# A change to a kernel

A Trainium2 kernel in raw Bass for eight cores. Each change is traced through the code before it is run; then its result is given, and at the end why.

## The inputs

From the reference program:

~~~python
D_MODEL = 1024
BATCH = 1
SEQ = 16384
DEPTH = 1
DEC_BATCH = 8
DEC_SEQ = 32
PAST_LEN = 4096
CHUNK = 64
MIX_WIDTH = D_MODEL
CONV_WIDTH = MIX_WIDTH // 2
CONV_HEADS = 8
CONV_K = 3
CONV_HIST = CONV_K - 1
POOL_WIDTH = MIX_WIDTH - CONV_WIDTH
POOL_WINDOWS = (2, 4, 8, 16)
POOL_GROUPS = len(POOL_WINDOWS)
POOL_GROUP = POOL_WIDTH // POOL_GROUPS
POOL_HIST = max(POOL_WINDOWS) - 1
IN_COLS = 3 * CONV_WIDTH + POOL_WIDTH
D_FF = 4 * D_MODEL
PLE_DIM = 256
EPS = 1e-6
kernel_name = "hybrid_conv_pool_streaming_encoder_step"
def setup_inputs(seed: int = 0) -> dict:
    key = jax.random.key(seed)
    ks = jax.random.split(key, 24)
    f32 = jnp.float32
    nrm = lambda k, s, sc: jax.random.normal(k, s, f32) * sc
    gain = lambda k, s: 1.0 + 0.05 * jax.random.normal(k, s, f32)
    return {
        "x_prompt": nrm(ks[0], (BATCH, SEQ, D_MODEL), 1.0),
        "x_sample": nrm(ks[1], (DEC_BATCH, DEC_SEQ, D_MODEL), 1.0),
        "state_conv": nrm(ks[2], (DEPTH, DEC_BATCH, CONV_HIST, CONV_WIDTH), 1.0),
        "state_pool": nrm(ks[3], (DEPTH, DEC_BATCH, POOL_HIST, POOL_WIDTH), 1.0),
        "p_prompt": nrm(ks[4], (DEPTH, BATCH, SEQ, PLE_DIM), 1.0),
        "p_sample": nrm(ks[5], (DEPTH, DEC_BATCH, DEC_SEQ, PLE_DIM), 1.0),
        "g_mix": gain(ks[6], (DEPTH, D_MODEL)),
        "w_in": nrm(ks[7], (DEPTH, D_MODEL, IN_COLS), D_MODEL ** -0.5),
        "w_conv": nrm(ks[8], (DEPTH, CONV_K, CONV_WIDTH), CONV_K ** -0.5),
        "w_pool": nrm(ks[9], (DEPTH, POOL_GROUPS, POOL_GROUP, POOL_GROUP), POOL_GROUP ** -0.5),
        "pool_scale": gain(ks[10], (DEPTH, POOL_WIDTH)),
        "w_out": nrm(ks[11], (DEPTH, MIX_WIDTH, D_MODEL), MIX_WIDTH ** -0.5),
        "g_mlp": gain(ks[12], (DEPTH, D_MODEL)),
        "w_up": nrm(ks[13], (DEPTH, D_MODEL, D_FF), D_MODEL ** -0.5),
        "w_down": nrm(ks[14], (DEPTH, D_FF, D_MODEL), D_FF ** -0.5),
        "g_ple": gain(ks[15], (DEPTH, D_MODEL)),
        "w_ple": nrm(ks[16], (DEPTH, PLE_DIM, D_MODEL), PLE_DIM ** -0.5),
        "w_ple_gate": nrm(ks[17], (DEPTH, D_MODEL, D_MODEL), D_MODEL ** -0.5),
        "g_final": gain(ks[18], (D_MODEL,)),
    }
~~~

## The kernel

This version passes the check below. Parts that the changes do not touch are left out, as marked.

~~~python
import contextlib
import numpy as np
import concourse.bass as bass
import concourse.mybir as mybir
from concourse.bass_utils import run_bass_kernel_spmd
F32 = mybir.dt.float32
BF16 = mybir.dt.bfloat16
AF = mybir.ActivationFunctionType
ALU = mybir.AluOpType
NCORES = 8
D = 1024
KD = 8
NPT = 2048
NSAMP = 32
NTOK = NPT + NSAMP
NHALO = 16
NT = 5
TS = (416, 416, 416, 416, 416)
OFF = tuple(sum(TS[:t]) for t in range(NT + 1))
assert OFF[NT] == NTOK
TW0 = TS[0] + NHALO
TM = max(TS)
L = NT - 1
LASTP = TS[L] - NSAMP
DFF = 4096
NB = 8
FB = DFF // NB
NI4 = D // 256
EPS = 1e-6
WINDOWS = (2, 4, 8, 16)
ARENA_BYTES = 212736
ZORDER = [("u", 0), ("u", 1), ("u", 2), ("u", 3), ("v", 0), ("v", 1), ("c", 0), ("c", 1), ("b", 0), ("b", 1),
          ("v", 2), ("v", 3), ("c", 2), ("c", 3), ("b", 2), ("b", 3)]
ZBASE = {"b": 0, "c": 512, "v": 1024, "u": 1536}
CHUNK_COLS = tuple(ZBASE[kind] + 128 * c for kind, c in ZORDER[::2])
NCST = 16 + 64 + 68 + 32
TREE_ON_POOL = (
# ... lines 38 to 43 left out
TREE_S_ON_POOL = {(0, 0), (2, 0), (2, 1), (2, 2), (3, 0), (3, 1), (3, 2), (3, 3)}
MS = (352, 352, 344, 344, 344, 344)
NM = len(MS)
MO = tuple(sum(MS[:m]) for m in range(NM + 1))
MM = max(MS)
PAIRS = NM // 2
assert MO[NM] == NTOK
NORMS = ((0, 0), (1, 0), (2, 0), (3, 0), (4, 0), (0, 1), (1, 1), (2, 1), (3, 1), (4, 1), (5, 1),
         (0, 2), (1, 2), (0, 3), (1, 3), (2, 2), (3, 2), (2, 3), (4, 2), (5, 2), (3, 3), (4, 3))
NI = {tg: m for m, tg in enumerate(NORMS)}
SECOND = {(5, 2), (4, 3)}
BEFORE = {m: max(i for i in range(m) if (NORMS[i] in SECOND) == (tg in SECOND)) if tg not in ((0, 0), (5, 2)) else 0 for tg, m in NI.items()}
GATES_IN = ((), (0, 1), (2,))
GATES_AT = 14
LM = NM - 1
UPS = [(p, c, h) for p in range(PAIRS) for ss in ([(0, 1), *((q,) for q in range(2, 8))] if p == 0 else [(q,) for q in range(8)])
       for h in range(2) for q in ss for c in range(4 * q, 4 * q + 4)]
UI = {u: i for i, u in enumerate(UPS)}
UPP = len(UPS) // PAIRS
M1, M2, M6, M5, M7, M3, M4 = range(7)
DORD = [(i, j) for i in range(D // 256) for j in range(7)]
DORD.remove((1, M1))
DORD.insert(2, (1, M1))
DI = {ij: n for n, ij in enumerate(DORD)}
XDONE = 28 * PAIRS
class Seen:
    def __init__(self, h):
        self.h, self.top = h, {}
    def wait_ge(self, sem, n):
        if self.top.get(sem, 0) < n:
            self.top[sem] = n
            self.h.wait_ge(sem, n)
class Bump:
    def __init__(self, base, limit):
        self.p = base
        self.limit = limit
    def take(self, nbytes):
        nbytes = (nbytes + 31) // 32 * 32
        o = self.p
        self.p += nbytes
        assert self.p <= self.limit, ("SBUF arena overflow", self.p, self.limit)
        return o
class Ctx:
    pass
def build_program():
    nc = bass.Bass("TRN2", target_bir_lowering=False)
    stack = contextlib.ExitStack()
    def din(name, shape):
        return nc.dram_tensor(name, list(shape), F32, kind="ExternalInput").ap()
    def dout(name, shape):
        return nc.dram_tensor(name, list(shape), F32, kind="ExternalOutput").ap()
    def sem(name):
        return stack.enter_context(nc.semaphore(name))
# ... lines 97 to 105 left out
    arena = stack.enter_context(nc.sbuf_tensor("arena", [128, ARENA_BYTES // 4], F32))
    PS = [stack.enter_context(nc.psum_tensor("ps%d" % i, [128, 512], F32)) for i in range(8)]
    ACCB = 6
    def vf32(off, n):
        return arena[:, off // 4: off // 4 + n]
    def vbf(off, n):
        return arena[:, off // 4: off // 4 + n // 2].bitcast(BF16)
    per = Bump(0, ARENA_BYTES)
    W = [TW0] + list(TS[1:])
    X = vf32(per.take(KD * (NHALO + NTOK) * 4), KD * (NHALO + NTOK)).rearrange("p (k n) -> p k n", k=KD)
# ... lines 116 to 122 left out
    RT = [vf32(per.take(TW0 * 4), TW0) for _ in range(4)]
    RM = [vf32(per.take(MM * 4), MM) for _ in range(4)]
# ... lines 125 to 127 left out
    RING = [vbf(win_o + 8192 * q, 4096) for q in range(4)]
    BT = 2 * 16 * MM
    T_o = per.take(6656 + 2 * KD * TW0)
    HA_o = (T_o + 6656, T_o)
    HZ = [vbf(HA_o[i], KD * W[i]).rearrange("p (k n) -> p k n", k=KD) for i in range(2)]
    SQ_o = per.take(KD * TM * 4)
    TMP = [vf32(per.take(MM * 4), MM) for _ in range(6)]
    assert per.p >= T_o + 3 * BT
    U_o = per.p
    def hm(m):
        return vbf(T_o + m % 2 * 2 * KD * MM, KD * MS[m]).rearrange("p (k n) -> p k n", k=KD)
    r = Bump(U_o, ARENA_BYTES)
    mix1_o = r.take(2 * KD * TM)
    CP, CS = Ctx(), Ctx()
    def piece(k, size, dt=4):
        o = r.take(k * size * dt)
        return (vf32(o, k * size) if dt == 4 else vbf(o, k * size)).rearrange("p (k n) -> p k n", k=k)
# ... lines 145 to 154 left out
    MIX = [vbf(o, KD * TM).rearrange("p (k n) -> p k n", k=KD) for o in (mix0_o, mix1_o)]
# ... lines 156 to 159 left out
    NS = [vbf(N_o + 4096 * i, 2048).rearrange("p (k n) -> p k n", k=16) for i in range(2)]
    wple = vbf(q.take(4096), 2048).rearrange("p (k n) -> p k n", k=2)
    PT = [vbf(q.take(4 * MM), 2 * MM).rearrange("p (k n) -> p k n", k=2) for _ in range(2)]
    R3 = [vf32(q.take(MM * 4), MM) for _ in range(2)]
    FH = [F_o[key] + 16 * MM for key in ((0, 0), (1, 0), (0, 1), (1, 1))]
    WG = [[vbf(o, 2048).rearrange("p (c k n) -> p c k n", c=2, k=KD) for o in os_] for os_ in (FH, [win_o + 4096 * i for i in range(4)])]
    TMG = [vf32(o + 4096, MM) for o in FH]
    def units(off, p):
        return vbf(off, 16 * MS[2 * p]).rearrange("p (k n) -> p k n", k=16)
    def FB_(p, par, half):
        return units(F_o[par, half], p)
    def TB(p, j):
        return FB_(p, 0, 1) if j == 3 else units(T_o + BT * {2: 0, 1: 1, 4: 2}[j], p)
    g = Bump(U_o, U_o + 4 * BT)
    HG = [vbf(o, KD * MM).rearrange("p (k n) -> p k n", k=KD) for o in (N_o, SQ_o, N_o, T_o, T_o + 2 * KD * MM, N_o)]
    SQA = vf32(SQ_o, KD * TM)
    SQ = SQA[:, 0:7 * TW0].rearrange("p (k n) -> p k n", k=7)
    SQB = vf32(g.take(KD * TM * 4), KD * TM)
    PT.append(vbf(g.take(4 * MM), 2 * MM).rearrange("p (k n) -> p k n", k=2))
    TMG_LAST = [vf32(g.take(MM * 4), MM) for _ in range(6)]
    def xt_(t, full=False):
        return X[:, :, 0 if full and t == 0 else NHALO + OFF[t]:NHALO + OFF[t] + TS[t]]
    def xs(t, k, full=False):
        return xt_(t, full)[:, k, :]
    def xm(m, k):
        return X[:, k, NHALO + MO[m]:NHALO + MO[m] + MS[m]]
    def xm4(m, half):
        return X[:, 4 * half:4 * half + 4, NHALO + MO[m]:NHALO + MO[m] + MS[m]]
    def width(t, g):
        return MS[t] if g else W[t]
    def tmg(m, d):
        b = TMG if m <= GATES_IN[2][-1] else TMG_LAST
        return b[(8 * m + d) % len(b)][:, 0:MS[m]], len(b)
    def scale_at(t, g):
        if g == 0:
            return RT[2 * (t % 2)]
        if g == 1:
            return RM[t % 4]
        if g == 2:
            return RT[t % 4]
        return R3[t % 2]
    def hg(m):
        return HG[m][:, :, 0:MS[m]]
    def sq_at(t, g):
        return SQB if (t, g) in SECOND else SQA
# ... lines 205 to 214 left out
    z_mm = {kind: sem("z_mm_" + kind) for kind in "uvcb"}
    pm_mm, o_mm, n_mm, u_mm, d_mm, g_mm = (sem(s + "_mm") for s in ("pm", "o", "n", "u", "d", "g"))
    sq0, sq0v, sq0a = sem("sq0"), sem("sq0v"), sem("sq0a")
    sq, nadd, nsum = sem("sq"), [sem("nadd0"), sem("nadd1")], sem("nsum")
# ... lines 219 to 235 left out
    BANK = {}
    def nth(p, i, j):
        return 28 * p + DI[i, j] + 1
    def tree_at(c, k):
        return c * (c + 1) // 2 + k
    def taken(kind, t, c):
        return [(z_ev[kind], 4 * t + c + 1)] + ([(z_ev_s[kind], c + 1)] if t == L else [])
    def tensor(h):
        pe = Seen(h)
        busy, kept, rot = [[] for _ in range(8)], {ACCB, ACCB + 1}, [0]
        def bank(name, evicted):
            while rot[0] % 8 in kept:
                rot[0] += 1
            b = rot[0] % 8
            rot[0] += 1
            for s, n in busy[b]:
                pe.wait_ge(s, n)
            busy[b] = evicted
            BANK[name] = b
            return PS[b]
        def z(t, i):
            kind, c = ZORDER[i]
            ps = bank(("z", t, kind, c), taken(kind, t, c))
            pe.wait_ge(win_in[i // 2], 16)
            for k in range(KD):
                pe.wait_ge(xg[t], k + 1 if (t, i) == (0, 0) else KD)
                m = h.matmul(ps[:, 0:W[t]], lhsT=win[:, i // 2, k, i % 2 * 128:i % 2 * 128 + 128], rhs=HZ[t % 2][:, k, 0:W[t]],
                             start=(k == 0), stop=(k == 7))
            m.then_inc(z_mm[kind], 1)
        def pm(t, c):
            ps = bank(("pm", t, c), [(pm_ev, 4 * t + c + 1)])
            pe.wait_ge(wpl_in, 16)
            pe.wait_ge(diff, 4 * t + c + 1)
            if t == 0:
                pe.wait_ge(fix, 2 * c + 2)
            n = LASTP if t == L else TS[t]
            m = h.matmul(ps[:, 0:n], lhsT=wpl[:, c, :], rhs=CP.dT[:, c, 0:n], start=True, stop=True)
            if t == L:
                pe.wait_ge(diff_s, c + 1)
                m = h.matmul(ps[:, LASTP:TS[t]], lhsT=wpl[:, c, :], rhs=CS.dT[:, c, :], start=True, stop=True)
            m.then_inc(pm_mm, 1)
        def o(t, d):
            ps = bank(("o", t, d), [(o_ev, 8 * t + d + 1)])
            pe.wait_ge(wout_in[d // 4], 16)
            pe.wait_ge(pm_ev, 4 * t + 4)
            pe.wait_ge(z_ev["b"], 4 * t + 4)
            if t == L:
                pe.wait_ge(z_ev_s["b"], 4)
            for i, k in enumerate((4, 5, 6, 7, 0, 1, 2, 3)):
                m = h.matmul(ps[:, 0:TS[t]], lhsT=wout[:, d // 4, k, (d % 4) * 128:(d % 4) * 128 + 128], rhs=MIX[t % 2][:, k, 0:TS[t]],
                             start=(i == 0), stop=(i == 7))
            m.then_inc(o_mm, 1)
        def total(t, g):
            m, n = NI[t, g], width(t, g)
            ps = bank(("n", t, g), [(y_done, 8 * t + 8)] if g == 3 else [(gh_done, KD * (t + 1))] if g == 2 and t >= 4 else [(ln, m + 1)])
            pe.wait_ge(ones_set, 1)
            pe.wait_ge(nsum, m)
            h.matmul(ps[:, 0:n], lhsT=ones, rhs=scale_at(t, g)[:, 0:n], start=True, stop=True).then_inc(n_mm, 1)
        def up(u):
            p, c, half = UPS[u]
            m, n = 2 * p + half, 16 * p + c // 4
            ps = bank(("u", u), [(relu, u + 1)])
            pe.wait_ge(ring_in[n % 4], 16 * (n // 4 + 1))
            w = RING[n % 4].rearrange("p (k n) -> p k n", k=KD)
            for k in range(KD):
                pe.wait_ge(h_done, KD * m + k + 1)
                mm = h.matmul(ps[:, 0:MS[m]], lhsT=w[:, k, c % 4 * 128:c % 4 * 128 + 128], rhs=hm(m)[:, k, :], start=(k == 0), stop=(k == 7))
            mm.then_inc(u_mm, 1)
# ... lines 304 to 341 left out
        def embed(m, d):
            ps = bank(("e", m, d), [(x_ev if m == LM and d >= 6 else g_mul, 8 * m + d + 1)])
            pe.wait_ge(ple_in, 16)
            pe.wait_ge(p_in[m], 16)
            for k in range(2):
                h.matmul(ps[:, 0:MS[m]], lhsT=wple[:, k, d * 128:(d + 1) * 128], rhs=PT[2 if m == LM else m % 2][:, k, 0:MS[m]], start=(k == 0), stop=(k == 1))
        def gate(m, d):
            embed(m, d)
            ps = bank(("g", m, d), [(g_sig, 8 * m + d + 1)])
            at = [p for p in range(PAIRS) if m in GATES_IN[p]]
            pe.wait_ge(gate_in[d // 2], 16 * (at[0] if at else PAIRS))
            w = WG[0 if at else 1][d // 2]
            for k in range(KD):
                pe.wait_ge(gh_done, KD * m + k + 1)
                mm = h.matmul(ps[:, 0:MS[m]], lhsT=w[:, d % 2, k, :], rhs=hg(m)[:, k, :], start=(k == 0), stop=(k == 7))
            mm.then_inc(g_mm, 1)
        def quarter(ps, q):
            a = (0, 2, 4, 6)[q]
            pe.wait_ge(ones_set, 1)
            pe.wait_ge(sq0a, q + 1)
            m = h.matmul(ps[:, 0:TW0], lhsT=ones, rhs=SQ[:, a, :], start=(q == 0), stop=(q == 3))
            if q == 3:
                m.then_inc(n_mm, 1)
        def warm(k, times):
            pe.wait_ge(xg[0], k + 1)
            for _ in range(times):
                h.matmul(PS[ACCB + 1][:, 0:TS[0]], lhsT=HZ[0][:, k, 0:128], rhs=HZ[0][:, k, 0:TS[0]], start=True, stop=True)
# ... lines 369 to 449 left out
        for k in range(KD):
# ... lines 451 to 456 left out
            m = h.matmul(ps[:, 0:MS[LM]], lhsT=ones, rhs=SQA[:, k * TM:k * TM + MS[LM]], start=(k == 0), stop=(k == 7))
        m.then_inc(n_mm, 1)
    def adder(e, h, t, g, half, part):
        m, n, sqs = NI[t, g], width(t, g), sq_at(t, g)
        base = 4 * half * TM
        if part < 2:
            w = (2 * n, n)[part]
            e.wait_ge(sq, 2 * m - 1 + half)
            e.wait_ge(nadd[half], 2 * (m - 1) + part)
            h.tensor_tensor(out=sqs[:, base:base + w], in0=sqs[:, base:base + w], in1=sqs[:, base + w:base + 2 * w], op=ALU.add).then_inc(nadd[half], 1)
            return
        e.wait_ge(nadd[0], 2 * m)
        e.wait_ge(nadd[1], 2 * m)
        if g == 0 and t >= 2:
            e.wait_ge(acc, 4 * (t - 1))
        if g == 1 and t >= 4:
            e.wait_ge(h_done, KD * (t - 3))
        if g == 2:
            e.wait_ge(z_ev["b"], 4 * NT)
            e.wait_ge(z_ev_s["b"], 4)
            e.wait_ge(gh_done, KD * (t - 3) if t >= 4 else 0)
        if g == 3 and t < 2:
            e.wait_ge(o_mm, 8 * NT)
        if g == 3 and t >= 2:
            e.wait_ge(scale, NI[t - 2, 3] + 1)
        h.tensor_tensor(out=scale_at(t, g)[:, 0:n], in0=sqs[:, 0:n], in1=sqs[:, 4 * TM:4 * TM + n], op=ALU.add).then_inc(nsum, 1)
    def tree_add(e, h, t, c, k, sample=False):
# ... lines 484 to 499 left out
    def vector(h):
        v = Seen(h)
        def ev(t, kind, c, sample=False):
            C, N = (CS, NSAMP) if sample else (CP, LASTP if t == L else TS[t])
# ... lines 504 to 530 left out
        def dif(t, c, sample=False):
            C, n = (CS, NSAMP) if sample else (CP, LASTP if t == L else TS[t])
            v.wait_ge(tree_s if sample else tree, (0 if sample else 10 * t) + tree_at(c, c) + 1)
            if t and not sample:
                v.wait_ge(pm_mm, 4 * (t - 1) + c + 1)
            h.scalar_tensor_tensor(out=C.dT[:, c, 0:n], in0=C.S[:, c % 2, 15:15 + n], scalar=1.0 / WINDOWS[c], in1=C.U[:, c, 15:15 + n],
                                   op0=ALU.mult, op1=ALU.subtract).then_inc(diff_s if sample else diff, 1)
# ... lines 538 to 552 left out
        def add(t, c, k, sample=False):
            if (c, k) not in (TREE_S_ON_POOL if sample else TREE_ON_POOL[t]):
                tree_add(v, h, t, c, k, sample)
        def o_add(t, d):
            v.wait_ge(o_mm, 8 * t + d + 1)
            h.tensor_tensor(out=xs(t, d), in0=xs(t, d), in1=PS[BANK["o", t, d]][:, 0:TS[t]], op=ALU.add).then_inc(o_ev, 1)
        def state_out(C, n, which, done):
            v.wait_ge(z_ev_s["c"] if C is CS else z_ev["c"], 4 if C is CS else 4 * NT)
            h.tensor_copy(out=C.so[:, :, 0:2], in_=C.hcv[:, :, n:n + 2]).then_inc(done, 1)
        def state_out2(C, n, done):
            v.wait_ge(z_ev_s["u"] if C is CS else z_ev["u"], 4 if C is CS else 4 * NT)
            v.wait_ge(done, 1)
            h.tensor_copy(out=C.so[:, :, 2:17], in_=C.U[:, :, n:n + 15]).then_inc(done, 1)
        def xh(m, k):
            p = m // 2
            v.wait_ge(scale, NI[m, 1] + 1)
            v.wait_ge(o_ev, 8 * (m if p == 0 else 3 if p == 1 else 4) + (8 if p else k + 1))
            if p == 0:
                v.wait_ge(z_mm["b"], 4 * (L + m))
            else:
                v.wait_ge(d_mm, nth(p - 1, NI4 - 1, M6))
            h.scalar_tensor_tensor(out=hm(m)[:, k, :], in0=xm(m, k), scalar=gcol[:, 1, k:k + 1], in1=RM[m % 4][:, 0:MS[m]],
                                   op0=ALU.mult, op1=ALU.mult).then_inc(h_done, 1)
        def up_relu(u):
            n = MS[2 * UPS[u][0]]
            v.wait_ge(u_mm, u + 1)
            v.wait_ge(f_done, u - 5)
            h.tensor_scalar_max(out=TMP[u % 6][:, 0:n], in0=PS[BANK["u", u]][:, 0:n], scalar1=0.0).then_inc(relu, 1)
        def hidden_sum(p, j, q):
# ... lines 582 to 589 left out
            else:
                v.wait_ge(t_sum[2], 4 * p + q + 1)
                v.wait_ge(nsum, NI[((5, 1), (1, 3), (2, 3))[p]])
                a, b = FB_(p, 1, 1) if j == 1 else FB_(p, 1, 0), TB(p, 2)
            h.tensor_tensor(out=TB(p, j)[:, ks, :], in0=a[:, ks, :], in1=b[:, ks, :], op=ALU.add if j == 2 else ALU.subtract).then_inc(t_sum[j], 1)
# ... lines 595 to 621 left out
        def d_add(p, i, j):
            n = MS[2 * p]
            v.wait_ge(d_mm, nth(p, i, j))
            v.wait_ge(o_ev, 8 * NT)
            if j in (M2, M7, M3):
                v.wait_ge(d_ev, nth(p, i, {M2: M1, M7: M5, M3: M6}[j]))
            x = xm(2 * p + (j in (M6, M5, M7, M3)), 2 * i + (j in (M5, M7, M4)))
            ps = PS[BANK[{M2: "a", M5: "c", M3: "c"}.get(j, "b"), p, i]][:, 0:n]
            h.tensor_tensor(out=x, in0=x, in1=ps, op=ALU.add).then_inc(d_ev, 1)
        def gh(m, k):
            v.wait_ge(scale, NI[m, 2] + 1)
            v.wait_ge(d_ev, 28 * (m // 2 + 1))
            v.wait_ge(d_mm, nth(m // 2, NI4 - 1, M7) if m < 3 else nth(PAIRS - 1, NI4 - 1, M6 if m < 5 else M7))
            h.scalar_tensor_tensor(out=hg(m)[:, k, :], in0=xm(m, k), scalar=gcol[:, 2, k:k + 1], in1=(PS[BANK["n", m, 2]] if m >= 4 else scale_at(m, 2))[:, 0:MS[m]],
                                   op0=ALU.mult, op1=ALU.mult).then_inc(gh_done, 1)
        def g_prod(m, d):
            v.wait_ge(g_sig, 8 * m + d + 1)
            ps, sig = PS[BANK["e", m, d]][:, 0:MS[m]], tmg(m, d)[0]
            h.tensor_tensor(out=ps if m == LM and d >= 6 else sig, in0=ps, in1=sig, op=ALU.mult).then_inc(g_mul, 1)
        def y(m, k):
            v.wait_ge(scale, NI[m, 3] + 1)
            h.scalar_tensor_tensor(out=xm(m, k), in0=xm(m, k), scalar=gcol[:, 3, k:k + 1], in1=PS[BANK["n", m, 3]][:, 0:MS[m]],
                                   op0=ALU.mult, op1=ALU.mult).then_inc(y_done, 1)
# ... lines 645 to 723 left out
        for t in (2, 3):
# ... lines 725 to 733 left out
            if t == 3:
                adder(v, h, 0, 1, 0, 0)
            ev(t, "v", 1)
            if t == 3:
# ... lines 738 to 773 left out
            if t == 3:
                adder(v, h, 1, 1, 0, 1)
            ev(t, "b", 1)
            second_half(t, ev, tap, o_add)
# ... lines 778 to 843 left out
        o_add(t - 1, 7)
        tap(t, 2, 2)
        xh(0, 6)
        ev(t, "c", 3)
        tap(t, 2, 3)
        ev(t, "c", 3, True)
        state_out(CP, LASTP, 0, so_done)
        xh(0, 7)
        tap(t, 3, 1)
        tap(t, 2, 1, True)
        tap(t, 3, 2)
        tap(t, 2, 2, True)
        tap(t, 3, 3)
        tap(t, 2, 3, True)
        ev(t, "b", 2)
        state_out2(CP, LASTP, so_done)
        tap(t, 3, 1, True)
        ev(t, "b", 3)
        tap(t, 3, 2, True)
        ev(t, "b", 2, True)
        tap(t, 3, 3, True)
        up_relu(0)
        ev(t, "b", 3, True)
        up_relu(1)
        state_out(CS, NSAMP, 0, so_done_s)
        state_out2(CS, NSAMP, so_done_s)
        for u in range(2, 8):
            up_relu(u)
            if u >= 4:
                xh(1, u - 4)
        for k in range(4, 8):
            xh(1, k)
        for d in range(KD):
            o_add(L, d)
        for p in range(PAIRS):
            for u in range(8 if p == 0 else 0, UPP):
                up_relu(UPP * p + u)
                if GATES_IN[p]:
                    m, two = 2 * p - 2, len(GATES_IN[p]) == 2
                    if 9 <= u < 13 or (two and 17 <= u < 21):
                        for k in range(2):
                            gh(m + (u >= 17), 2 * (u - (17 if u >= 17 else 9)) + k)
                    if u in (2, 6):
                        adder(v, h, m + (u == 6), 2, 0, 0)
                        adder(v, h, m + (u == 6), 2, 0, 1)
                    if u in (3, 7):
                        adder(v, h, m + (u == 7), 2, 1, 0)
                        adder(v, h, m + (u == 7), 2, 1, 1)
                        adder(v, h, m + (u == 7), 2, 0, 2)
                    g = u - GATES_AT - 1
                    if 0 <= g < 8 * len(GATES_IN[p]):
                        g_prod(m + g // 8, g % 8)
                    if u == 34 or (two and u == 39):
                        adder(v, h, m + (u == 39), 3, 0, 0)
                        adder(v, h, m + (u == 39), 3, 0, 1)
                    if u == 35 or (two and u == 40):
                        adder(v, h, m + (u == 40), 3, 1, 0)
                        adder(v, h, m + (u == 40), 3, 1, 1)
                        adder(v, h, m + (u == 40), 3, 0, 2)
                    if 40 < u < 45 or (two and 45 <= u < 49):
                        for k in range(2):
                            y(m + (u >= 45), 2 * (u - (45 if u >= 45 else 41)) + k)
                if u in (33, 37, 52):
                    hidden_sum(p, 3, (33, 37, 52).index(u))
                if u == 58:
                    weight_sum(p, 0, 3)
                if u == 60:
                    weight_sum(p, 0, 2)
                if u in (61, 62):
                    hidden_sum(p, 2, u - 61)
            hidden_sum(p, 3, 3)
            hidden_sum(p, 2, 2)
            hidden_sum(p, 2, 3)
            last_pair = p + 1 == PAIRS
            for i, j in DORD:
                d_add(p, i, j)
                if (i, j) == (0, M1):
                    hidden_sum(p, 1, 0)
                    weight_sum(p, 0, 1)
                    hidden_sum(p, 1, 1)
                if (i, j) == (0, M2):
                    hidden_sum(p, 1, 2)
                    hidden_sum(p, 1, 3)
                if (i, j) == (1, M1):
                    weight_sum(p, 0, 4)
                if (i, j) == (0, M6):
                    hidden_sum(p, 4, 0)
                    hidden_sum(p, 4, 1)
                if (i, j) == (0, M5):
                    hidden_sum(p, 4, 2)
                    hidden_sum(p, 4, 3)
                if i and j == M2:
                    weight_sum(p, i, 4)
                if i < NI4 - 1 and j == M7:
                    weight_sum(p, i + 1, 3)
                    weight_sum(p, i + 1, 2)
                if i < NI4 - 1 and j == M3:
                    weight_sum(p, i + 1, 1)
                if i == NI4 - 1 and j in (M6, M5, M7, M3, M4):
                    for q in {M6: range(3), M5: range(3, 7), M7: range(7, 10), M3: range(10, 13), M4: range(13, 16)}[j]:
                        if last_pair:
                            if q < 8:
                                gh(3, q)
                        else:
                            xh(2 * p + 2 + q // 8, q % 8)
        for half, part in ((0, 0), (0, 1), (1, 0), (1, 1), (0, 2)):
            adder(v, h, 4, 2, half, part)
        for d in range(KD):
            g_prod(3, d)
            if d >= 3 and d < 7:
                gh(4, 2 * d - 6)
                gh(4, 2 * d - 5)
            if d == 6:
                adder(v, h, 5, 2, 0, 0)
                adder(v, h, 5, 2, 0, 1)
        adder(v, h, 5, 2, 1, 0)
        adder(v, h, 5, 2, 1, 1)
        adder(v, h, 5, 2, 0, 2)
        for d in range(KD):
            g_prod(4, d)
            if d >= 5:
                for k in {5: (0, 1), 6: (2, 3, 4), 7: (5, 6, 7)}[d]:
                    gh(5, k)
        for d in range(KD):
            y(3, d)
            g_prod(5, d)
        n = MS[LM]
        for d in (6, 7):
            v.wait_ge(g_mul, 8 * LM + d + 1)
            v.wait_ge(x_ev, 8 * LM + d)
            h.tensor_tensor(out=xm(LM, d), in0=xm(LM, d), in1=PS[BANK["e", LM, d]][:, 0:n], op=ALU.add).then_inc(x_ev, 1)
        v.wait_ge(x_ev, 8 * NM)
        v.wait_ge(nsum, NI[3, 3])
        v.wait_ge(n_mm, NI[3, 3] + 1)
        h.tensor_tensor(out=SQA[:, 7 * TM:7 * TM + n], in0=xm(LM, 7), in1=xm(LM, 7), op=ALU.mult).then_inc(fsqd, 1)
        for k in range(5):
            y(LM - 1, k)
        for k in (0, 2, 4, 6, 7):
            v.wait_ge(fin_ps, 1)
            v.wait_ge(fsq, 4)
            v.wait_ge(fsqp, 3)
            h.scalar_tensor_tensor(out=xm(LM, k), in0=xm(LM, k), scalar=gcol[:, 3, k:k + 1], in1=PS[BANK["n", LM, 3]][:, 0:n],
                                   op0=ALU.mult, op1=ALU.mult).then_inc(yv, 1)
    def second_half(t, ev, tap, o_add):
        o_add(t - 1, 4)
        ev(t, "v", 2)
        o_add(t - 1, 5)
        ev(t, "v", 3)
        o_add(t - 1, 6)
        ev(t, "c", 2)
        tap(t, 2, 1)
        o_add(t - 1, 7)
        tap(t, 2, 2)
        ev(t, "c", 3)
        tap(t, 2, 3)
        ev(t, "b", 2)
        tap(t, 3, 1)
        tap(t, 3, 2)
        tap(t, 3, 3)
        ev(t, "b", 3)
    def scalar(h):
        a = Seen(h)
        def times_g(t, k):
            if t:
                a.wait_ge(x_in[t][k // 4], 16)
            else:
                a.wait_ge(x0_in[k // 2], 16)
            if t >= 2:
                a.wait_ge(z_mm["b"], 4 * (t - 1))
            a.wait_ge(cst_in, 16)
            h.activation(out=HZ[t % 2][:, k, 0:W[t]], in_=xs(t, k, True), func=AF.Copy, scale=gcol[:, 0, k:k + 1]).then_inc(xg[t], 1)
        def squares(t, g, half):
            m, n = NI[t, g], width(t, g)
            if g == 0:
                a.wait_ge(x_in[t][half], 16)
            elif g == 1:
                a.wait_ge(o_ev, 8 * (0, 1, 2, 3, 4, 4)[t] + 4 * half + 4)
            elif g == 2:
                a.wait_ge(d_ev, 28 * (t // 2 + 1))
                a.wait_ge(d_mm, 28 * (t // 2 + 1))
            else:
                a.wait_ge(x_ev, 8 * t + 4 * half + 4)
                a.wait_ge(g_mm, 8 * (GATES_IN[t // 2 + 1][-1] + 1) if t < 3 else 0)
            a.wait_ge(nsum, BEFORE[m])
            if m == 1:
                a.wait_ge(n_mm, 1)
            out = sq_at(t, g)[:, 4 * half * TM:4 * half * TM + 4 * n].rearrange("p (k n) -> p k n", k=4)
            h.activation(out=out, in_=xm4(t, half) if g else xt_(t, True)[:, 4 * half:4 * half + 4, :], func=AF.Square).then_inc(sq, 1)
        def root(t, g):
            m, n = NI[t, g], width(t, g)
            dst, ps = scale_at(t, g)[:, 0:n], PS[BANK["n", t, g]][:, 0:n]
            a.wait_ge(eps_set, 1)
            a.wait_ge(n_mm, m + 1)
            h.activation(out=dst, in_=ps, func=AF.Ln, bias=epsb[:, 0:1]).then_inc(ln, 1)
            a.wait_ge(ln, m + 1)
            h.activation(out=ps if g == 3 or (g == 2 and t >= 4) else dst, in_=dst, func=AF.Exp, scale=-0.5).then_inc(scale, 1)
            if g == 0:
                a.wait_ge(scale, m + 1)
                if t >= 2:
                    a.wait_ge(z_ev["v"], 4 * (t - 1))
                h.activation(out=RT[2 * (t % 2) + 1][:, 0:n], in_=dst, func=AF.Square).then_inc(scale2, 1)
        def roll_u(t, c):
            a.wait_ge(diff, 4 * t + c + 1)
            if t == 0:
                a.wait_ge(fix, 2 * c + 2)
            h.copy(out=CP.U[:, c, 0:15], in_=CP.U[:, c, TS[t]:TS[t] + 15]).then_inc(keep_u, 1)
        def roll_c(t, c):
            a.wait_ge(taps, 2 * (4 * t + c) + 2)
            h.copy(out=CP.hcv[:, c, 0:2], in_=CP.hcv[:, c, TS[t]:TS[t] + 2]).then_inc(keep_c, 1)
        def tap_0(t, c, sample=False):
            C, n, mo = (CS, NSAMP, LASTP) if sample else (CP, LASTP if t == L else TS[t], 0)
            b = 0 if sample else 4 * t
            a.wait_ge((z_ev_s if sample else z_ev)["c"], b + c + 1)
            a.wait_ge(acc_s if sample else acc, b + c - 1)
            if sample:
                a.wait_ge(acc, 4 * L + c + 1)
            if t == L:
                a.wait_ge(acc_s, c - 1)
            a.wait_ge(hist_set, 2)
            if t == 0 and c == 1:
                a.wait_ge(z_mm["u"], 1)
            h.activation(out=PS[ACCB + c % 2][:, mo:mo + n], in_=C.hcv[:, c, 0:n], func=AF.Copy,
                         scale=ccol[:, c:c + 1]).then_inc(tap0_s if sample else tap0, 1)
        def pool_mix(t, c):
            a.wait_ge(pm_mm, 4 * t + c + 1)
            a.wait_ge(o_mm, 8 * (t - 1))
            h.activation(out=MIX[t % 2][:, 4 + c, 0:TS[t]], in_=PS[BANK["pm", t, c]][:, 0:TS[t]], func=AF.Copy,
                         scale=ccol[:, 12 + c:13 + c]).then_inc(pm_ev, 1)
        def hidden(u):
            p, c, half = UPS[u]
            n = MS[2 * p]
            a.wait_ge(relu, u + 1)
            if u < 8:
                a.wait_ge(diff, 4 * NT)
                a.wait_ge(o_mm, 8 * L)
            else:
                a.wait_ge(o_mm, 8 * NT)
            if GATES_IN[p] and c >= 16:
# ... lines 1082 to 1084 left out
        def sigmoid(m, d):
            out, n = tmg(m, d)
            a.wait_ge(g_mm, 8 * m + d + 1)
            a.wait_ge(x_ev, 8 * m + d + 1 - n)
            h.activation(out=out, in_=PS[BANK["g", m, d]][:, 0:MS[m]], func=AF.Sigmoid).then_inc(g_sig, 1)
# ... lines 1090 to 1116 left out
        roll_u(1, 0)
        pool_mix(0, 2)
        roll_c(0, 3)
        pool_mix(0, 3)
        roll_u(1, 1)
        roll_u(1, 2)
        squares(2, 0, 0)
        tap_0(1, 0)
        for k in range(3):
            times_g(2, k)
        squares(2, 0, 1)
        tap_0(1, 1)
        for k in range(3, 8):
            times_g(2, k)
        roll_c(1, 0)
        roll_c(1, 1)
        squares(3, 0, 0)
        roll_u(1, 3)
        squares(3, 0, 1)
        tap_0(1, 2)
        root(2, 0)
        roll_c(1, 2)
        tap_0(1, 3)
        for t in (2, 3):
            for k in range(3):
                times_g(t + 1, k)
            pool_mix(t - 1, 0)
            for k in range(3, 5):
                times_g(t + 1, k)
            pool_mix(t - 1, 1)
            for k in range(5, 7):
                times_g(t + 1, k)
            pool_mix(t - 1, 2)
            times_g(t + 1, 7)
            pool_mix(t - 1, 3)
            roll_c(t - 1, 3)
            roll_u(t, 0)
            squares(*((4, 0) if t == 2 else (0, 1)), 0)
            roll_u(t, 1)
            squares(*((4, 0) if t == 2 else (0, 1)), 1)
            roll_u(t, 2)
            tap_0(t, 0)
            if t == 2:
                roll_c(t, 0)
            tap_0(t, 1)
            if t == 3:
                roll_c(t, 0)
                squares(1, 1, 0)
                squares(1, 1, 1)
                roll_c(t, 1)
                roll_u(t, 3)
                squares(2, 1, 0)
            else:
                roll_u(t, 3)
                roll_c(t, 1)
            root(t + 1, 0)
            tap_0(t, 2)
            if t == 3:
                squares(2, 1, 1)
            if t == 2:
                roll_c(t, 2)
            tap_0(t, 3)
        roll_c(3, 2)
        roll_c(3, 3)
        for c in range(4):
            pool_mix(3, c)
        root(0, 1)
        tap_0(4, 0)
        tap_0(4, 1)
        tap_0(4, 0, True)
        tap_0(4, 1, True)
        root(1, 1)
        tap_0(4, 2)
        tap_0(4, 3)
        tap_0(4, 2, True)
        tap_0(4, 3, True)
        for u in range(4):
            hidden(u)
        for c in range(4):
            pool_mix(L, c)
        for u in range(4, 8):
            hidden(u)
        root(2, 1)
        for p in range(PAIRS):
            for v in range(8 if p == 0 else 0, UPP):
                hidden(UPP * p + v)
                if p == 0 and v in (12, 26, 40):
                    for half in range(2):
                        squares({12: 3, 26: 4, 40: 5}[v], 1, half)
                if p == 0 and v in (30, 44, 58):
                    root({30: 3, 44: 4, 58: 5}[v], 1)
                if GATES_IN[p]:
                    m = 2 * p - 2
                    if v in (0, 4):
                        for half in range(2):
                            squares(m + (v == 4), 2, half)
                    if v in (8, 12):
                        root(m + (v == 12), 2)
                    g = v - GATES_AT - 1
                    if 0 <= g < 8 * len(GATES_IN[p]):
                        sigmoid(m + g // 8, g % 8)
                    if v in (39, 44)[:len(GATES_IN[p])]:
                        root(m + (v == 44), 3)
                    if v in (31, 36)[:len(GATES_IN[p])]:
                        for half in range(2):
                            squares(m + (v == 36), 3, half)
        for half in range(2):
            squares(4, 2, half)
        for m in (3, 4):
            for d in range(KD):
                sigmoid(m, d)
                if m == 3 and d in (4, 5):
                    squares(5, 2, d - 4)
                if (m, d) in ((3, 3), (4, 4)):
                    root(m + 1, 2)
                if m == 4 and d == 1:
                    squares(3, 3, 1)
                if (m, d) == (3, 7) or (m, d) == (4, 6):
                    squares(m, 3, 0)
                if m == 4 and d == 7:
                    root(3, 3)
        n = MS[LM]
        def final_square(k):
            a.wait_ge(x_ev, 8 * LM + k + 1)
            a.wait_ge(nsum, NI[3, 3])
            h.activation(out=SQA[:, k * TM:k * TM + n], in_=xm(LM, k), func=AF.Square).then_inc(fsq, 1)
        def final_g(k):
            a.wait_ge(x_ev, 8 * LM + k + 1)
            if k == 1:
                a.wait_ge(fsq, 2)
            else:
                a.wait_ge(fsqp, k - 2)
            h.activation(out=xm(LM, k), in_=xm(LM, k), func=AF.Copy, scale=gcol[:, 3, k:k + 1]).then_inc(ya, 1)
        def gain_4(k):
            a.wait_ge(sq, 2 * NI[4, 3])
            h.activation(out=xm(4, k), in_=xm(4, k), func=AF.Copy, scale=gcol[:, 3, k:k + 1]).then_inc(ya_4, 1)
        for d in range(KD):
            sigmoid(LM, d)
            if d == 1:
                squares(LM - 1, 3, 1)
            if d in (2, 3, 6):
                gain_4({2: 5, 3: 6, 6: 7}[d])
            if d == 4:
                final_square(0)
            if d == 5:
                final_square(1)
                final_g(1)
            if d == 6:
                final_square(2)
        root(LM - 1, 3)
        a.wait_ge(scale, NI[4, 3] + 1)
        h.activation(out=R3[0][:, 0:MS[4]], in_=R3[0][:, 0:MS[4]], func=AF.Exp, scale=-0.5).then_inc(sb_4, 1)
        final_square(6)
        final_g(3)
        final_g(5)
        rt, ps = R3[LM % 2], PS[BANK["n", LM, 3]][:, 0:n]
        a.wait_ge(n_mm, len(NORMS) + 1)
        a.wait_ge(scale, NI[3, 3] + 1)
        h.activation(out=rt[:, 0:n], in_=ps, func=AF.Ln, bias=epsb[:, 0:1]).then_inc(ln, 1)
        a.wait_ge(ln, len(NORMS) + 1)
        h.activation(out=ps, in_=rt[:, 0:n], func=AF.Exp, scale=-0.5).then_inc(fin_ps, 1)
        a.wait_ge(fin_ps, 1)
        h.activation(out=rt[:, 0:n], in_=rt[:, 0:n], func=AF.Exp, scale=-0.5).then_inc(fin_sb, 1)
        for k in (6, 7):
            a.wait_ge(yp_4, k - 4)
            h.dma_start(out=yt[4][:, k * MS[4]:(k + 1) * MS[4]], in_=xm(4, k)).then_inc(stored, 16)
        for k in (1, 3, 5):
            a.wait_ge(yp, (k + 1) // 2)
            h.dma_start(out=yt[LM][:, k * n:(k + 1) * n], in_=xm(LM, k)).then_inc(stored, 16)
    def gpsimd(h):
        p = Seen(h)
        loaded = [0]
        def load_win(i):
            h.dma_start(out=win[:, i, :, :], in_=w_in[i].rearrange("p (k n) -> p k n", k=KD)).then_inc(win_in[i], 16)
        def load(count=1):
            for n in range(loaded[0], loaded[0] + count):
                p_, i = divmod(n, 16)
                if n < 4:
                    p.wait_ge(z_mm["u"], 4 * NT)
                    if n >= 1:
                        p.wait_ge(z_mm["v"], 4 * L + (2 if n == 1 else 4))
                        p.wait_ge(z_mm["c"], 4 * L + (4 if n == 3 else 2))
                    if n >= 2:
                        p.wait_ge(z_mm["b"], 4 * L + (4 if n == 3 else 2))
                else:
                    was, j = divmod(n - 4, 16)
                    if j < 8:
                        p.wait_ge(u_mm, UI[was, 4 * j + 3, 1] + 1)
                    else:
                        p.wait_ge(d_mm, nth(was, (j - 8) // 2, M4 if j % 2 else M5))
                src = w_up[i] if i < 8 else w_down[(i - 8) // 2, i % 2]
                h.dma_start(out=RING[n % 4], in_=src).then_inc(ring_in[n % 4], 16)
            loaded[0] += count
        def load_p(m):
            if m < 2:
                p.wait_ge(o_mm, 8 * NT)
            elif m < LM:
                p.wait_ge(g_mm, 8 * (m - 1))
            else:
                p.wait_ge(d_mm, XDONE)
            h.dma_start(out=PT[2 if m == LM else m % 2][:, :, 0:MS[m]], in_=ppt[m].rearrange("p (k n) -> p k n", k=2)).then_inc(p_in[m], 16)
        def load_gate(p_, i):
            p.wait_ge(d_mm, nth(p_ - 1, NI4 - 1, (M1, M2, M7, M3)[i]))
            h.dma_start(out=WG[0][i], in_=w_gate[i].rearrange("p (c k n) -> p c k n", c=2, k=KD)).then_inc(gate_in[i], 16)
        def add(t, c, k, sample=False):
            if (c, k) in (TREE_S_ON_POOL if sample else TREE_ON_POOL[t]):
                tree_add(p, h, t, c, k, sample)
        def repair(c, j):
            tmp = CP.S[:, 1 - c % 2, 15:31]
            if j == 0:
                p.wait_ge(cst_in, 16)
                p.wait_ge(tree, tree_at(c, c) + 1)
                h.tensor_tensor(out=tmp, in0=CP.S[:, c % 2, 15:31], in1=invc[:, c, :], op=ALU.mult).then_inc(fix, 1)
            else:
                p.wait_ge(fix, 2 * c + 1)
                p.wait_ge(diff, c + 1)
                h.tensor_tensor(out=CP.dT[:, c, 0:16], in0=tmp, in1=CP.U[:, c, 15:31], op=ALU.subtract).then_inc(fix, 1)
        def g_add(m, d):
            p.wait_ge(g_mul, 8 * m + d + 1)
            h.tensor_tensor(out=xm(m, d), in0=xm(m, d), in1=tmg(m, d)[0], op=ALU.add).then_inc(x_ev, 1)
        def norm_adds(t, g, *parts):
            for half, part in parts:
                adder(p, h, t, g, half, part)
        for i in range(8):
            if i == 0:
                p.wait_ge(x0_in[0], 16)
            load_win(i)
            if i in (2, 3):
                f = i - 2
                h.dma_start(out=xt_(1)[:, 4 * f:4 * f + 4, :],
                            in_=xt[1][:, 4 * f * TS[1]:(4 * f + 4) * TS[1]].rearrange("p (k n) -> p k n", k=4)).then_inc(x_in[1][f], 16)
        h.dma_start(out=wpl, in_=w_pool.rearrange("p (g n) -> p g n", g=4)).then_inc(wpl_in, 16)
        for i in range(2):
            h.dma_start(out=wout[:, i, :, :], in_=w_out[i].rearrange("p (k n) -> p k n", k=KD)).then_inc(wout_in[i], 16)
        add(0, 0, 0)
        repair(0, 0)
        repair(0, 1)
        add(0, 1, 1)
        repair(1, 0)
        repair(1, 1)
        add(0, 2, 0)
        norm_adds(1, 0, (0, 0))
        repair(2, 0)
        norm_adds(1, 0, (0, 1))
        repair(2, 1)
        add(0, 3, 1)
        norm_adds(1, 0, (1, 0))
        repair(3, 0)
        norm_adds(1, 0, (1, 1))
        repair(3, 1)
        norm_adds(1, 0, (0, 2))
        for c in range(4):
            for k in range(c + 1):
                add(1, c, k)
        norm_adds(2, 0, (0, 0), (0, 1), (1, 0), (1, 1), (0, 2))
        norm_adds(3, 0, (0, 0), (1, 0), (0, 1), (1, 1), (0, 2))
        add(2, 1, 1)
        add(2, 2, 0)
        add(2, 2, 2)
        norm_adds(4, 0, (0, 0), (1, 0))
        add(2, 3, 2)
        norm_adds(4, 0, (0, 1))
        add(2, 3, 3)
        norm_adds(4, 0, (1, 1), (0, 2))
        add(3, 0, 0)
        add(3, 1, 1)
        add(3, 2, 0)
        add(3, 2, 2)
        norm_adds(0, 1, (0, 1), (1, 0), (1, 1))
        add(3, 3, 1)
        norm_adds(0, 1, (0, 2))
        add(3, 3, 3)
        norm_adds(1, 1, (0, 0), (1, 0), (1, 1), (0, 2))
        norm_adds(2, 1, (0, 0), (0, 1), (1, 0), (1, 1), (0, 2))
        add(4, 0, 0, True)
        add(4, 1, 0)
        add(4, 1, 1)
        load()
        add(4, 2, 0)
        for k in range(3):
            add(4, 2, k, True)
        add(4, 2, 2)
        for k in range(4):
            add(4, 3, k, True)
        add(4, 3, 0)
        add(4, 3, 2)
        load(3)
        load(2)
        ALLP = ((0, 0), (1, 0), (0, 1), (1, 1), (0, 2))
        norm_adds(3, 1, *ALLP)
        p.wait_ge(o_mm, 8 * NT)
        h.dma_start(out=wple, in_=w_ple.rearrange("p (k n) -> p k n", k=2)).then_inc(ple_in, 16)
        load_p(0)
        load_p(1)
        load()
        norm_adds(4, 1, *ALLP)
        load(2)
        norm_adds(5, 1, *ALLP)
        load(7)
        for p_ in range(1, PAIRS):
            load(2)
            load_gate(p_, 0)
            load_gate(p_, 1)
            load()
            load_gate(p_, 2)
            load_gate(p_, 3)
            load()
            load(2)
            for m in GATES_IN[p_]:
                for d in range(KD):
                    g_add(m, d)
                load()
            if p_ == 1:
                load_p(2)
                load_p(3)
            else:
                load()
            load(8)
        p.wait_ge(d_mm, nth(PAIRS - 1, 2, M4))
        for i in range(4):
            h.dma_start(out=WG[1][i], in_=w_gate[i].rearrange("p (c k n) -> p c k n", c=2, k=KD)).then_inc(gate_in[i], 16)
        load_p(4)
        load_p(5)
        for m in (3, 4, 5):
            if m == 3:
                for d in range(7):
                    g_add(3, d)
                norm_adds(3, 3, (0, 0))
                g_add(3, 7)
                norm_adds(3, 3, (0, 1))
            else:
                g_add(m, 0)
                norm_adds(m - 1, 3, (1, 0))
                g_add(m, 1)
                norm_adds(m - 1, 3, (1, 1), (0, 2))
                g_add(m, 2)
                g_add(m, 3)
            if m == 4:
                g_add(m, 4)
                norm_adds(m, 3, (0, 0))
                g_add(m, 5)
                norm_adds(m, 3, (0, 1))
                g_add(m, 6)
                g_add(m, 7)
        n = MS[LM]
        def square(k, done):
            h.tensor_tensor(out=SQA[:, k * TM:k * TM + n], in0=xm(LM, k), in1=xm(LM, k), op=ALU.mult).then_inc(done, 1)
        p.wait_ge(nsum, NI[3, 3])
        p.wait_ge(x_ev, 8 * LM + 4)
        square(3, fsqp)
        g_add(LM, 4)
        g_add(LM, 5)
        p.wait_ge(x_ev, 8 * LM + 5)
        square(4, fsqp)
        p.wait_ge(x_ev, 8 * LM + 6)
        square(5, fsqp)
        for i, k in enumerate((5, 6, 7)):
            p.wait_ge(ya_4, i + 1)
            p.wait_ge(sb_4, 1)
            h.tensor_tensor(out=xm(4, k), in0=xm(4, k), in1=R3[0][:, 0:MS[4]], op=ALU.mult).then_inc(yp_4, 1)
        for i, k in enumerate((1, 3, 5)):
            p.wait_ge(ya, i + 1)
            p.wait_ge(fin_sb, 1)
            h.tensor_tensor(out=xm(LM, k), in0=xm(LM, k), in1=R3[LM % 2][:, 0:n], op=ALU.mult).then_inc(yp, 1)
    def sync(h):
        s = Seen(h)
        h.dma_start(out=cst, in_=cstd).then_inc(cst_in, 16)
        for q in range(4):
            h.dma_start(out=X[:, 2 * q:2 * q + 2, 0:TW0], in_=xt[0][:, 2 * q * TW0:(2 * q + 2) * TW0].rearrange("p (k n) -> p k n", k=2)).then_inc(x0_in[q], 16)
        for t in range(2, NT):
            if t == 2:
                s.wait_ge(wout_in[0], 16)
            else:
                s.wait_ge(x_in[t - 1][0], 16)
                s.wait_ge(x_in[t - 1][1], 16)
            for f in range(2):
                h.dma_start(out=xt_(t)[:, 4 * f:4 * f + 4, :],
                            in_=xt[t][:, 4 * f * TS[t]:(4 * f + 4) * TS[t]].rearrange("p (k n) -> p k n", k=4)).then_inc(x_in[t][f], 16)
        s.wait_ge(so_done, 2)
        h.dma_start(out=st_p.rearrange("p (c n) -> p c n", c=4), in_=CP.so).then_inc(stored, 16)
        s.wait_ge(so_done_s, 2)
        h.dma_start(out=st_s.rearrange("p (c n) -> p c n", c=4), in_=CS.so).then_inc(stored, 16)
        def store(m, k):
            s.wait_ge(y_done, 8 * m + k + 2)
            h.dma_start(out=yt[m][:, k * MS[m]:(k + 2) * MS[m]].rearrange("p (k n) -> p k n", k=2),
                        in_=X[:, k:k + 2, NHALO + MO[m]:NHALO + MO[m] + MS[m]]).then_inc(stored, 16)
        for m in range(LM):
            for k in range(0, KD if m < LM - 1 else 4, 2):
                store(m, k)
        n = MS[LM]
        s.wait_ge(y_done, 8 * 4 + 5)
        h.dma_start(out=yt[4][:, 4 * MS[4]:5 * MS[4]], in_=xm(4, 4)).then_inc(stored, 16)
        s.wait_ge(yp_4, 1)
        h.dma_start(out=yt[4][:, 5 * MS[4]:6 * MS[4]], in_=xm(4, 5)).then_inc(stored, 16)
        for i, k in enumerate((0, 2, 4, 6, 7)):
            s.wait_ge(yv, i + 1)
            h.dma_start(out=yt[LM][:, k * n:(k + 1) * n], in_=xm(LM, k)).then_inc(stored, 16)
        s.wait_ge(stored, 16 * (2 + 4 * (LM - 1) + 6 + KD))
    with nc.Block() as block:
        block.tensor(tensor)
        block.sync(sync)
        block.gpsimd(gpsimd)
        block.scalar(scalar)
        block.vector(vector)
    stack.close()
    return nc
def _cst(core, w_conv, pool_scale, sconv, spool, gains):
    out = np.empty((128, NCST), np.float32)
    out[:, 0:12] = w_conv.reshape(12, 128).T
    out[:, 12:16] = pool_scale.reshape(4, 128).T
    for g, w in enumerate(WINDOWS):
        cnt = np.minimum(np.arange(16) + 1, w) if core == 0 else np.full(16, w)
        out[:, 16 + 16 * g:32 + 16 * g] = (1.0 / cnt.astype(np.float32))[None, :]
    hist = np.concatenate([sconv, spool], axis=0).reshape(17, 4, 128)
    out[:, 80:148] = hist.transpose(2, 1, 0).reshape(128, 68)
    out[:, 148:180] = np.stack(gains).reshape(32, 128).T
    return out
def _rows(w, k):
    return np.ascontiguousarray(w.reshape(k, 128, -1).transpose(1, 0, 2).reshape(128, -1))
def kernel(x_prompt, x_sample, state_conv, state_pool, p_prompt, p_sample, g_mix, w_in, w_conv,
           w_pool, pool_scale, w_out, g_mlp, w_up, w_down, g_ple, w_ple, w_ple_gate, g_final):
    f = lambda a: np.ascontiguousarray(np.asarray(a, dtype=np.float32))
    xpr = f(x_prompt)[0]; xsm = f(x_sample); ppr = f(p_prompt)[0, 0]; psmp = f(p_sample)[0]
    sc = f(state_conv)[0]; spl = f(state_pool)[0]
    wi = f(w_in)[0]; wo = f(w_out)[0]; wu = f(w_up)[0]; wd = f(w_down)[0]
    gains = [f(g_mix)[0], f(g_mlp)[0], f(g_ple)[0], f(g_final)]
    shared = {
        "w_in": np.stack([_rows(wi[:, c:c + 256], 8) for c in CHUNK_COLS]),
        "w_out": np.stack([_rows(wo[:, 512 * h:512 * (h + 1)], 8) for h in range(2)]),
        "w_up": np.stack([_rows(wu[:, FB * j:FB * (j + 1)], 8) for j in range(NB)]),
        "w_down": np.ascontiguousarray(wd.reshape(16, 2, 128, NI4, 256).transpose(3, 1, 2, 0, 4).reshape(NI4, 2, 128, 4096)),
        "w_ple": _rows(f(w_ple)[0], 2), "w_gate": np.ascontiguousarray(f(w_ple_gate)[0].reshape(KD, 128, 4, 2, 128).transpose(2, 1, 3, 0, 4).reshape(4, 128, 2048)),
        "w_pool": np.ascontiguousarray(f(w_pool)[0].transpose(1, 0, 2).reshape(128, 512)),
    }
    in_maps = []
    for c in range(NCORES):
        m = dict(shared)
        halo = xpr[c * NPT - NHALO:c * NPT] if c > 0 else np.zeros((NHALO, D), np.float32)
        tok = np.concatenate([xpr[c * NPT:(c + 1) * NPT], xsm[c]], axis=0)
        for t in range(NT):
            rows = tok[OFF[t]:OFF[t + 1]]
            m["xt%d" % t] = _rows((rows if t else np.concatenate([halo, rows], axis=0)).T, KD)
        pt = np.concatenate([ppr[c * NPT:(c + 1) * NPT], psmp[c]], axis=0)
        for t in range(NM):
            m["ppt%d" % t] = _rows(pt[MO[t]:MO[t + 1]].T, 2)
        m["cst"] = _cst(c, f(w_conv)[0], f(pool_scale)[0], sc[c], spl[c], gains)
        in_maps.append(m)
    nc = build_program()
    res = run_bass_kernel_spmd(nc, in_maps, core_ids=list(range(NCORES)))
    rs = res.results
# ... lines 1567 to 1570 left out
    def state(a):
        return np.ascontiguousarray(a.reshape(128, 4, 17).transpose(2, 1, 0).reshape(17, 512))
# ... lines 1573 to 1577 left out
~~~

## The check

Each version is built for the chip and then run in the instruction-level simulator with its race detector on. The run must end, and the outputs must be finite and agree with the reference within bounds. A version can fail by a data race, a semaphore race, a deadlock, NaN or inf, wrong values, a read of memory that it has not written, or a refusal by the build. The simulator fills memory that was never written with NaN and refuses most reads of bytes that still belong to an earlier tile. The race detector takes semaphore waits and drains, with what follows from them, as order. Queue order serves between TensorE's matmuls and transposes, except in the row-tile case below; on another engine it does not order a compute instruction's write after an earlier compute instruction's read, whatever the distance. It also counts as data races, when nothing orders them, two engines on one PSUM bank and 32-partition quadrant, reads included; two matmuls from different row tiles of one tiling mode into one bank and quadrant; and two Pool instructions in which different Q7 cores both read or both write the same 16 partitions, the cores being counted from each operand's start partition. A wait on an engine's compute instruction covers its earlier compute instructions. Most reads of SBUF or PSUM bytes last written under another tensor's name are refused, padding included.

## Change 1, to the kernel above

~~~diff
--- before.py
+++ after.py
@@ -956,14 +956,12 @@
             if d == 6:
                 adder(v, h, 5, 2, 0, 0)
                 adder(v, h, 5, 2, 0, 1)
-        adder(v, h, 5, 2, 1, 0)
-        adder(v, h, 5, 2, 1, 1)
-        adder(v, h, 5, 2, 0, 2)
         for d in range(KD):
+            if d < 3:
+                adder(v, h, 5, 2, *((1, 0), (1, 1), (0, 2))[d])
             g_prod(4, d)
-            if d >= 5:
-                for k in {5: (0, 1), 6: (2, 3, 4), 7: (5, 6, 7)}[d]:
-                    gh(5, k)
+            for k in {4: (0, 1, 2, 3), 5: (4, 5), 6: (6, 7)}.get(d, ()):
+                gh(5, k)
         for d in range(KD):
             y(3, d)
             g_prod(5, d)
@@ -1229,7 +1227,7 @@
                     squares(5, 2, d - 4)
                 if (m, d) in ((3, 3), (4, 4)):
                     root(m + 1, 2)
-                if m == 4 and d == 1:
+                if m == 4 and d == 3:
                     squares(3, 3, 1)
                 if (m, d) == (3, 7) or (m, d) == (4, 6):
                     squares(m, 3, 0)
@@ -1448,7 +1446,9 @@
                 g_add(m, 0)
                 norm_adds(m - 1, 3, (1, 0))
                 g_add(m, 1)
-                norm_adds(m - 1, 3, (1, 1), (0, 2))
+                norm_adds(m - 1, 3, (1, 1))
+                p.wait_ge(n_mm, NI[5, 2] + 1)
+                norm_adds(m - 1, 3, (0, 2))
                 g_add(m, 2)
                 g_add(m, 3)
             if m == 4:
~~~

### Trace

1. The hunks in order.
 - Vector: the `adder(v, h, 5, 2, ...)` parts (1,0), (1,1), (0,2) move into the `g_prod(4, d)` loop, before d = 0, 1, 2. They touch SQB, RT[1], `sq`, `nadd`, `nsum`.
 - Vector: `gh(5, k)` moves from d = 5, 6, 7 to d = 4 (k 0-3), 5 (4, 5), 6 (6, 7). It touches HG[5], xm(5), the PSUM bank of ("n", 5, 2), `gh_done`.
 - Scalar: `squares(3, 3, 1)` moves from after sigmoid(4,1) to after sigmoid(4,3). It touches SQA's upper half and `sq`.
 - Pool: in the `else` branch (m = 4 and 5), `p.wait_ge(n_mm, NI[5, 2] + 1)` goes before part (0,2) of norm (m-1, 3). It touches `n_mm`, `nsum`.

2. Indices from NORMS: (4,2) is 18, (5,2) is 19, (3,3) is 20, (4,3) is 21. SECOND holds (5,2) and (4,3), which use SQB; (3,3) uses SQA. The new wait is `n_mm` >= 20. BEFORE[(3,3)] is 18, BEFORE[(4,3)] is 19.

3. The moved adders. Part (1,0) waits `sq` >= 2*19-1+1 = 38 and `nadd[1]` >= 36. Norm 0 adds nothing to `sq`, so 38 is `squares(5, 2, 1)`, issued at (m, d) = (3, 5). Part (1,1) waits `nadd[1]` >= 37. Part (0,2) waits both at 38; `nadd[0]` reaches 38 from the (0,0) and (0,1) parts placed at d == 6 of the preceding loop. For g = 2, t = 5 it also waits `gh_done` >= 16, long met. Each RAW in SQB has its wait, so same-engine queue order is not relied on.

4. Can Pool's norm (3,3) disturb `nadd`? Its (0,0) waits `nadd[0]` >= 38 and its (1,0) waits `nadd[1]` >= 38, the latter met only after Vector's part (1,1) at d = 1. Increments 37 and 38 are Vector's, 39 and 40 Pool's. No wait can be met by the wrong increment. Pool issues (1,0) after `g_add(4, 0)`, which needs `g_mul` 33 = g_prod(4,0); Vector's next instruction is then (1,1), with no wait on Pool.

5. Is `nsum` still ordered? Increment 19 is Vector's (0,2), increment 20 Pool's (0,2) of (3,3). In the old text Vector's (0,2) preceded g_prod(4,0), so `g_add(4, 0)`'s wait on `g_mul` covered it. Now (0,2) lies after g_prod(4,1), and `g_add(4, 1)` covers only that. `nadd[1]` >= 40 covers (1,1), not (0,2). Without more, Pool could bring `nsum` to 19 in place of Vector, and `total(5, 2)` (`pe.wait_ge(nsum, m)`, m = 19) would be released wrongly. The new wait closes it: `n_mm` counts one for `quarter` and one per `total`, so 20 is the completion of total(5,2), which itself waited for `nsum` 19. Total(3,3), the 21st, needs `nsum` 20 and cannot stand in for it. Hence Vector's 19 precedes Pool's 20. The wait also runs at m = 5, where `Seen` drops it; increment 21 follows 20 on Pool.

6. The other `nsum` waits. `squares(4, 3, ...)` waits 19; `final_square` waits 20; total(3,3) waits 20. All match counts reached in the forced order 18, 19, 20, 21. The SQB rewrite by squares(4,3) is therefore after Vector's (0,2) has read SQB.

7. The moved `squares(3, 3, 1)`. Program order of `sq` on Scalar: (5,2) halves at (3,4), (3,5) give 37, 38; (3,3,0) at (3,7) gives 39; (3,3,1) at (4,3) gives 40; (4,3,0) at (4,6) gives 41; (4,3,1) during LM gives 42. Order is unchanged, and `gain_4`'s wait for 42 still fits. It waits `x_ev` >= 8*3+4+4 = 32 and `nsum` >= 18. The latter means (4,2)'s last SQA read is over. Pool's (1,0) waits `sq` >= 2*20-1+1 = 40, so it reads after the write. The later rewrite of xm(3) by `y(3, k)` waits `scale` 21, behind total(3,3). That is closed.

8. Does the later square make a cycle through slots? `sigmoid(4, d)` waits `x_ev` >= 33+d-6: 27 at d = 0, 30 at d = 3, 31 at d = 4, 33 at d = 6, 34 at d = 7. Value 32 is `g_add(3, 7)`, which Pool reaches after norm (3,3) part (0,0), needing `sq` 39 and `nadd[0]` 38; both come earlier. So sigmoid(4,3) and square (3,3,1) do not need anything behind Pool's stop at (1,0). Then Pool does g_add(4,1), (1,1), and waits `n_mm` 20. Scalar meanwhile runs sigmoid(4,4) (31) and `root(5, 2)`, which waits `n_mm` 20 too. Sigmoid(4,7) needs 34 = g_add(4,1), ahead of the Pool wait. squares(4,3,0) at (4,6) needs `x_ev` 36 = g_add(4,3), behind it, but Scalar has passed root(5,2) by then, so `n_mm` 20 is already met. No cycle between Scalar and Pool.

9. Moved `gh(5, k)`. At d = 4, after g_prod(4,4) (`g_sig` 37), it waits `scale` >= 20, i.e. root(5,2), issued directly after sigmoid(4,4). That root needs total(5,2), fed by Vector's (0,2) at d = 2, already issued. No cycle. The read of `PS[BANK["n", m, 2]]` follows the Scalar Exp into that bank by `scale`; the bank is released on `gh_done` 48, still the last gh. `gh_done` order stays gh(4, 0-7) at d = 3-6 of the prior loop, then gh(5). HG[5] at N_o is still guarded by `d_mm` at (PAIRS-1, NI4-1, M7). All eight k are covered once.

10. RT[1], written by (0,2), was last used by (1,2), whose `gh` reads are covered by `gh_done` 16. R3[1], written by Pool's (3,3) part (0,2), waits `scale` >= 15. Neither guard moved.

11. Tensor side. The positions of total(5,2) and total(3,3) among the gates are in the part left out of `kernel`. Total(5,2) now needs g_prod(4,1), hence gate(4,0) and gate(4,1); it would block only if queued ahead of gate(4,1). Total(3,3) now needs sigmoid(4,3), hence gate(4,3). The consumers are root(5,2) after sigmoid(4,4) and root(3,3) after sigmoid(4,7), leaving room for both later placements. If total(5,2) came as late as after gate(4,7), its bank and those gates' banks depend on `g_sig` and `g_mul` of m = 4, and Vector's only new stop, gh(5) at d = 4, comes after g_prod(4,4). With two banks per d in a rotation of eight, that still advances. No printed line makes a cycle.

12. Weighing. Operands and shapes of every moved instruction are unchanged. The riskiest change is Pool's `nsum` increment for (3,3) against Vector's for (5,2); `p.wait_ge(n_mm, NI[5, 2] + 1)` closes it through total(5,2). The remaining risk is a deadlock if a hidden total stands very early among the gates of m = 4. The forecast is that the version passes.

Verdict before the run: it passes the check (chance of passing: 86 in 100).

### Result

The version passed the check. It also gave the right result on a Trainium2 chip.

## Why change 1 passed

A near version failed with a semaphore race:

~~~text
SemaphoreRace: Pool (I-5897) increments semaphore 159:nsum from 19 to 20 and is not ordered after PE (I-5161)'s wait for it >= 19, which can be met by DVE (I-8857) (incremented it to 19) and also by this update: on hardware the wait may pass after either.
~~~

From that version to this one:

~~~diff
--- before.py
+++ after.py
@@ -1447,5 +1447,7 @@
                 norm_adds(m - 1, 3, (1, 0))
                 g_add(m, 1)
-                norm_adds(m - 1, 3, (1, 1), (0, 2))
+                norm_adds(m - 1, 3, (1, 1))
+                p.wait_ge(n_mm, NI[5, 2] + 1)
+                norm_adds(m - 1, 3, (0, 2))
                 g_add(m, 2)
                 g_add(m, 3)
~~~

The place most easily broken is `nsum`, which Vector and Pool both raise. Vector's `adder(v, h, 5, 2, 0, 2)` makes it 19, and Pool's part (0,2) of norm (3,3) makes it 20. `total(5, 2)` waits for 19.

Change 1 moves Vector's part behind `g_prod(4, 1)`. Pool's `g_add(4, 1)` waits only for `g_mul` 34, so it no longer covers that part. Pool's other waits, `nadd` at 40, reach back only to Vector's (1,1). Before the change, Vector's (0,2) stood ahead of `g_prod(4, 0)`, and `g_mul` 33 covered it.

`p.wait_ge(n_mm, NI[5, 2] + 1)` restores the order. It asks for `n_mm` 20, the completion of `total(5, 2)`, whose own `nsum` wait needed Vector's increment. Total (3,3) needs `nsum` 20, so it cannot supply that count early.

The near version lacks only this wait. Its message names exactly the Pool update "from 19 to 20", the PE wait ">= 19" and DVE's increment to 19. The deciding rule is the message's: a wait must not be one that another update, ordered neither after the wait nor after the increments it counted, can also meet. The PE wait is likely the one in `total(5, 2)`; the message gives only an id. The near version on a chip was not run.

The trace in hindsight. Step 5 decided it: it found that `g_add(4, 1)` does not reach Vector's (0,2), and closed the gap with `n_mm` 20. The near version's message confirms the gap, and the pass, from a version that differs only by this wait, confirms the closing. Recounted: norms (5,2), (3,3) and (4,3) are 19, 20 and 21; `sq` runs 37 to 42 in Scalar's order; `gh_done` 48 frees the bank. Step 11 rested on left-out tensor lines, and its "rotation of eight" was a guess, since `kept` starts with two banks and its later contents are not printed. The pass settles the doubt left there, that a hidden total placed very early could deadlock.

To carry over. When an adder that raises a semaphore shared by two engines is moved past an instruction whose completion the other engine waits for, check that the other engine's next increment is still ordered after it, or after the wait it releases.
